# A change to a kernel

A Trainium2 kernel in Tile. Each change is traced through the code before it is run; then its result is given, and at the end why.

## The inputs

From the reference program:

~~~python
D_MODEL = 2048
BATCH = 1
SEQ = 256
DEPTH = 2
CHUNK = 64
N_EVEN = (DEPTH + 1) // 2
N_ODD = DEPTH // 2
D_A = D_MODEL // 2
A_HEADS = 8
A_HEAD_DIM = D_A // A_HEADS
CONV_W = 4
LRU_C = 8.0
D_B = D_MODEL // 2
B_GROUPS = 8
B_GROUP_DIM = D_B // B_GROUPS
B_BLOCK = 128
C_HEADS = 8
C_HEAD_DIM = (D_MODEL // 2) // C_HEADS
D_C = C_HEADS * C_HEAD_DIM
SB_QBLOCK = 128
D_D = D_MODEL // 2
POOL_WINDOWS = (2, 4, 8, 16)
D_GROUPS = len(POOL_WINDOWS)
D_GROUP_DIM = D_D // D_GROUPS
D_FF = -(-8 * D_MODEL // (3 * 256)) * 256
ALPHA = (2 * DEPTH) ** 0.25
BETA = (8 * DEPTH) ** -0.25
EPS = 1e-5
kernel_name = "hybrid_rglru_gmlp_stickbreak_pool_deepnorm"
_first_inputs = setup_inputs
_narrow_inputs = setup_inputs
~~~

The reference program's inputs, by name, type and shape:

~~~text
x: float32 [1, 256, 2048]
c: float32 [1, 2048]
ada_w: float32 [2, 2048, 12288]
ada_b: float32 [2, 12288]
norm_g: float32 [2, 2, 2048]
norm_b: float32 [2, 2, 2048]
ffn_w_gate: float32 [2, 2048, 5632]
ffn_w_up: float32 [2, 2048, 5632]
ffn_w_down: float32 [2, 5632, 2048]
ab_w_in: float32 [1, 2048, 4096]
ab_conv_w: float32 [1, 4, 1024]
ab_conv_b: float32 [1, 1024]
ab_w_r: float32 [1, 8, 128, 128]
ab_b_r: float32 [1, 8, 128]
ab_w_i: float32 [1, 8, 128, 128]
ab_b_i: float32 [1, 8, 128]
ab_lambda: float32 [1, 1024]
ab_vnorm_g: float32 [1, 1024]
ab_vnorm_b: float32 [1, 1024]
ab_w_s: float32 [1, 8, 128, 128]
ab_b_s: float32 [1, 8, 128]
ab_w_out: float32 [1, 2048, 2048]
cd_w_in: float32 [1, 2048, 4096]
cd_w_pool: float32 [1, 4, 256, 256]
cd_pool_scale: float32 [1, 1024]
cd_w_out: float32 [1, 2048, 2048]
~~~

## The kernel

This version passes the check below.

~~~python
from contextlib import ExitStack, nullcontext
import concourse.bass as bass
import concourse.tile as tile
from concourse import bass_utils, mybir
from concourse._compat import with_exitstack
F32 = mybir.dt.float32
F32R = mybir.dt.float32r
AF = mybir.ActivationFunctionType
ALU = mybir.AluOpType
PSUM = bass.MemoryType.PSUM
P = 128
S = 256
D = 2048
KB = D // P
CH = 4
NB = 512
FF = 5632
NPAN = FF // NB
HEADS = 8
ALPHA = 4.0 ** 0.25
EPS = 1e-5
QSCALE = 128.0 ** -0.5
WINDOWS = (2, 4, 8, 16)
RATE_E = 1.0
RAW_GA = (0, 1)
RAW_OUT = (0, 1)
PAD = 16
FOLD = 2
BY_DMA = ('t3', 't4')
_VEC = {}
_off = 0
for _name, _n in (("ng", 48), ("nb", 48), ("cw", 32), ("cb", 8), ("br", 8), ("bi", 8),
                  ("lam", 8), ("bs", 8), ("psc", 8), ("icnt", 16), ("ab", 192)):
    _VEC[_name] = (_off, _off + _n)
    _off += _n
NVEC = _off
@with_exitstack
def trunk_kernel(ctx, tc, I, out):
    nc = tc.nc
    V, A, G, T = nc.vector, nc.scalar, nc.gpsimd, nc.tensor
    def pool(name, bufs, **kw):
        return ctx.enter_context(tc.tile_pool(name=name, bufs=bufs, **kw))
    const = pool("const", 1)
    p_raw = pool("raw", 4)
    p_h = pool("wh", 4)
    p_l = pool("wl", 4)
    p_xs = pool("xs", 4)
    p_res = pool("res", 1)
    p_row = pool("rows", 1)
    p_t = pool("tmp", 2)
    p_d = pool("dram", 2, space=bass.MemoryType.DRAM)
    silc = const.tile([P, D], F32, name="silc")
    nc.sync.dma_start(silc[0:1, :], I["c"])
    vec = const.tile([P, NVEC], F32, name="vec")
    nc.sync.dma_start(vec, I["vec"])
    ident = const.tile([P, P], F32, name="ident")
    negu = const.tile([P, P], F32, name="negu")
    ones = const.tile([P, P], F32, name="ones")
    G.memset(ones, 1.0)
    nones = const.tile([P, P], F32, name="nones")
    G.memset(nones, -1.0)
    mhalf = const.tile([P, 1], F32, name="mhalf")
    G.memset(mhalf, -0.5)
    half = const.tile([P, 1], F32, name="half")
    G.memset(half, 0.5)
    def vc(name, i, n=1):
        a = _VEC[name][0] + i
        return vec[:, a:a + n]
    mark = {"hold": None}
    def after_of(hold):
        return nullcontext() if hold is None else tc.issue_after(hold.ins)
    def split(src, hp, lp, shape, hname, lname):
        h = hp.tile(shape, F32R, name=hname)
        l = lp.tile(shape, F32R, name=lname)
        A.activation(h, src, AF.Copy)
        mark["v"] = V.tensor_tensor(l, src, h, op=ALU.subtract)
        return h, l
    mods = {}
    for l in range(2):
        for s in range(2):
            for nm in ("sc", "sh", "gt"):
                mods[l, s, nm] = const.tile([P, KB], F32, name=f"m{l}{s}{nm}")
    def ada_dot(acc, l, idx, kb):
        w = p_raw.tile([P, D], F32, name="w")
        nc.sync.dma_start(w, I["ada_w"][l, idx, kb])
        with after_of(mark["hold"]):
            for hf in range(2):
                cs = slice(hf * 1024, hf * 1024 + 1024)
                V.scalar_tensor_tensor(w[:, cs], w[:, cs], 1.0, silc[:, cs], op0=ALU.mult, op1=ALU.mult,
                                       accum_out=acc[:, hf:hf + 1])
    def ada_final(acc, l, s, nm, idx, k0, n):
        m = mods[l, s, nm][:, k0:k0 + n]
        V.tensor_tensor(m, acc[:, :, 0], acc[:, :, 1], op=ALU.add)
        bias = vc("ab", (6 * l + idx) * KB + k0, n)
        if nm == "sh":
            V.tensor_tensor(m, m, bias, op=ALU.add)
        else:
            V.scalar_tensor_tensor(m, m, 1.0, bias, op0=ALU.add, op1=ALU.add)
        ln = 2 * l + s - 1
        if nm == "sh" and ln >= 0:
            sc = mods[l, s, "sc"][:, k0:k0 + n]
            t4 = p_t.tile([P, n], F32, name="t4")
            V.tensor_tensor(t4, vc("nb", ln * 16 + k0, n), sc, op=ALU.mult)
            V.tensor_tensor(m, m, t4, op=ALU.add)
            V.tensor_tensor(sc, sc, vc("ng", ln * 16 + k0, n), op=ALU.mult)
    def ada_tiles(l, s, part, q, n=CH):
        for nm, idx in (("sc", 3 * s + 1), ("sh", 3 * s)) if part == "s" else (("gt", 3 * s + 2),):
            acc = p_t.tile([P, n, 2], F32, name="ga")
            for j in range(n):
                ada_dot(acc[:, j], l, idx, n * q + j)
                if j == n - 1:
                    ada_final(acc, l, s, nm, idx, n * q, n)
                yield
    def chain(units):
        for u in units:
            if callable(u):
                u()
            else:
                yield from ada_tiles(*u)
    def drain(gen, n=10 ** 6):
        for _ in range(n):
            if next(gen, 0) == 0:
                return
    def load_raw(src):
        w = p_raw.tile([P, 4, NB], F32, name="w")
        nc.sync.dma_start(w, src)
        return w
    def room_in(*names):
        def get(i):
            pl, name = names[i]
            return pl.tile([P, 2, NB], F32R, name=name)
        return get
    def load_spare(src, tiles):
        w = load_raw(src)
        out_ = []
        for hf in range(2):
            h, l = tiles[2 * hf:2 * hf + 2]
            ws = w[:, 2 * hf:2 * hf + 2]
            A.activation(h, ws, AF.Copy)
            mark["v"] = V.tensor_tensor(l, ws, h, op=ALU.subtract)
            out_.append((h, l))
        return out_
    def load_w(src, hold=None):
        w = load_raw(src)
        with after_of(hold):
            return [split(w[:, 2 * hf:2 * hf + 2], p_h, p_l, [P, 2, NB], "h", "l") for hf in range(2)]
    def products32(bk, x, w, tb, halves, first, last):
        ts = slice(tb * P, tb * P + P)
        for hf in halves:
            for k in (2 * hf, 2 * hf + 1):
                T.matmul(bk, x[:, k, ts], w[:, k], start=first and k == 0, stop=last and k == 3)
    def products(bk, st, hl, tb, halves, first, last):
        xh, xl = st
        ts = slice(tb * P, tb * P + P)
        for hf in halves:
            h, l = hl[hf]
            for j in range(2):
                k = 2 * hf + j
                T.matmul(bk, xh[:, k, ts], h[:, j], start=first and k == 0, stop=False)
                T.matmul(bk, xh[:, k, ts], l[:, j], start=False, stop=False)
                T.matmul(bk, xl[:, k, ts], h[:, j], start=False, stop=last and k == 3)
    psum = {}
    def spread(dst, n, bank, func):
        for i in range(n):
            cs = slice(i * NB, i * NB + NB)
            bk = bank(i)
            T.matmul(bk, ones[0:1, :], dst[0:1, cs], start=True, stop=True)
            A.activation(dst[:, cs], bk, func)
    def open_psum():
        psum["acc"] = pool("psacc", 6, space=PSUM)
        psum["aux"] = pool("psaux", 2, space=PSUM)
    def acc_bank():
        return psum["acc"].tile([P, NB], F32, name="acc")
    def linear(groups, chunks, wsrc, stat, evac, after=None, pump=None, opened=None, close=None,
               raw=None, hold=None, spare=None):
        ng, nch = len(groups), len(chunks)
        total = ng * nch
        tail = 1 if spare is None else 2
        for gi, group in enumerate(groups):
            banks = opened if gi == 0 and opened is not None else {}
            for ci, ch in enumerate(chunks):
                first, last = ci == 0, ci == nch - 1
                left = total - gi * nch - ci
                if first and banks:
                    if last:
                        for tb in range(2):
                            for nb in group:
                                evac(nb, tb, banks[nb, tb])
                    continue
                if close is not None and left == tail + 1 and pump is not None:
                    drain(pump.gen)
                if close is not None and left == tail:
                    rest = chunks[ci:]
                    sts = [stat(gi, c) for c in rest]
                    hls = {nb: [load_spare(wsrc(nb, c), [spare(4 * n + i) for i in range(4)]) if m else load_w(wsrc(nb, c))
                                for m, c in enumerate(rest)] for n, nb in enumerate(group)}
                    def finish(nb, tb):
                        for i in range(tail):
                            products(banks[nb, tb], sts[i], hls[nb][i], tb, range(2), False, i == tail - 1)
                    close(group, finish, banks, evac, tail == 2)
                    break
                st = stat(gi, ch)
                for nb in group:
                    xr = raw(gi, ci, nb) if raw is not None else None
                    held = hold if total - left <= 1 else None
                    hl = load_w(wsrc(nb, ch), held) if xr is None else load_raw(wsrc(nb, ch))
                    flush(mark["v"])
                    for hf in range(2):
                        for tb in range(2):
                            if first and hf == 0:
                                banks[nb, tb] = acc_bank()
                            if xr is None:
                                products(banks[nb, tb], st, hl, tb, (hf,), first, last)
                            else:
                                products32(banks[nb, tb], xr, hl, tb, (hf,), first, last)
                    if last:
                        for tb in range(2):
                            evac(nb, tb, banks[nb, tb])
                    if pump is not None and not (close is not None and left <= tail + 1):
                        mark["hold"] = held
                        pump()
                        mark["hold"] = None
            if after is not None:
                after(gi)
    def xs_split(src):
        return split(src, p_xs, p_xs, [P, CH, S], "xh", "xl")
    def transposed(src, n):
        pt = psum["aux"].tile([P, n, P], F32, name="aux")
        for i in range(n):
            T.transpose(pt[:, i], src[:, i * P:(i + 1) * P], ident)
        return pt
    def rows(l, s):
        rg = p_row.tile([P, D], F32, name="rg")
        nc.sync.dma_start(rg, I["norm_g"][l, s:s + 1, :].partition_broadcast(P))
        rb = p_row.tile([P, D], F32, name="rb")
        nc.sync.dma_start(rb, I["norm_b"][l, s:s + 1, :].partition_broadcast(P))
        return rg, rb
    gates = {}
    def gate_rows(l, s):
        gb = p_row.tile([P, D], F32, name="gb")
        pt = psum["aux"].tile([KB, P], F32, name="aux")
        T.transpose(pt, mods[l, s, "gt"], ident)
        g16 = p_t.tile([KB, P], F32, name="g16")
        A.activation(g16, pt, AF.Copy)
        if l == 0 and s == 0:
            for c in range(4):
                pt = psum["aux"].tile([P, CH, P], F32, name="aux")
                for j in range(CH):
                    k = CH * c + j
                    T.matmul(pt[:, j], ident[0:KB, k:k + 1].to_broadcast([KB, P]), g16, start=True, stop=True)
                A.activation(gb[:, c * NB:c * NB + NB], pt, AF.Copy)
            gates[l, s] = gb
            return
        gd = p_d.tile([1, D], F32, name="gd")
        nc.sync.dma_start(gd.rearrange("o (k p) -> (o k) p", p=P), g16)
        nc.sync.dma_start(gb, gd.partition_broadcast(P))
        gates[l, s] = gb
    def make_resid(x, key, stats):
        def evac(nb, tb, bk, between=None, now=False):
            cs = slice(nb * NB, nb * NB + NB)
            e = p_t.tile([P, NB], F32, name="t512")
            V.tensor_tensor(e, bk, gates[key][:, cs], op=ALU.mult)
            if between is not None:
                between()
            def rest():
                V.scalar_tensor_tensor(x[:, tb, cs], x[:, tb, cs], ALPHA, e, op0=ALU.mult, op1=ALU.add)
                V.bn_stats(stats[tb][:, nb], x[:, tb, cs])
            if now:
                rest()
            else:
                later.append(rest)
        return evac
    later = []
    def flush(behind):
        if later:
            with tc.issue_after(behind.ins):
                for f in later:
                    f()
            later.clear()
    def norm_stats(stats):
        mv = p_t.tile([P, 2], F32, name="mv")
        V.bn_aggr(mv, stats)
        rs = p_t.tile([P, 1], F32, name="rs")
        V.tensor_scalar(rs, mv[:, 1:2], EPS, None, op0=ALU.add)
        G.tensor_tensor(rs, rs, mhalf, op=ALU.pow)
        return mv[:, 0:1], rs
    ENGINES = {nc.vector.engine, nc.scalar.engine, nc.tensor.engine}
    def normalize(l, s, x, stats, group2, src2, once, now=range(4)):
        nl, ns = (l, 1) if s == 0 else (1, 0)
        Gc, Bc = mods[nl, ns, "sc"], mods[nl, ns, "sh"]
        r = {"xs": []}
        def xn(tb, c):
            cs = slice(c * NB, c * NB + NB)
            return V.tensor_scalar(x[:, tb, cs], x[:, tb, cs], *r[tb], op0=ALU.subtract, op1=ALU.mult)
        def affine(hx, tb, c):
            pt = transposed(x[:, tb, c * NB:c * NB + NB], 4)
            for j in range(CH):
                k = 4 * c + j
                if j >= 4:
                    V.tensor_scalar(hx[:, j], pt[:, j], Gc[:, k:k + 1], Bc[:, k:k + 1], op0=ALU.mult, op1=ALU.add)
                else:
                    A.activation(hx[:, j], pt[:, j], AF.Identity, scale=Gc[:, k:k + 1], bias=Bc[:, k:k + 1])
        def halves(hx, tb, c):
            ts = slice(tb * P, tb * P + P)
            h, l_ = r["xs"][c]
            A.activation(h[:, :, ts], hx, AF.Copy)
            r["end"] = V.tensor_tensor(l_[:, :, ts], hx, h[:, :, ts], op=ALU.subtract)
        def chunk(tb, c):
            hx = p_t.tile([P, CH, P], F32, name="t512")
            affine(hx, tb, c)
            halves(hx, tb, c)
        def close(group, finish_, banks, evac, early):
            n0, n1 = group
            with tc.manual_schedule(engines=ENGINES):
                for nb, tb in ((n0, 0), (n1, 0), (n0, 1)) + (() if early else ((n1, 1),)):
                    finish_(nb, tb)
                evac(n0, 0, banks[n0, 0], now=True)
                evac(n1, 0, banks[n1, 0], now=True)
                r[0] = norm_stats(stats[0])
                if early:
                    xn(0, 0)
                    xn(0, 1)
                    evac(n0, 1, banks[n0, 1], now=True)
                else:
                    evac(n0, 1, banks[n0, 1], lambda: xn(0, 0), now=True)
                r["xs"] = [(p_xs.tile([P, CH, S], F32R, name="xh"), p_xs.tile([P, CH, S], F32R, name="xl"))
                           for _ in range(4)]
                ws = {nb: load_raw(src2(nb, 0)) for nb in group2}
                nb2 = r["banks"] = {}
                hx = p_t.tile([P, CH, S], F32, name="hx0", bufs=1)
                affine(hx[:, :, 0:P], 0, 0)
                if early:
                    finish_(n1, 1)
                evac(n1, 1, banks[n1, 1], now=True)
                r[1] = norm_stats(stats[1])
                r["hold"] = xn(1, 0)
                if not early:
                    xn(0, 1)
                xn(1, 1)
                for nb in group2:
                    nb2[nb, 0] = acc_bank()
                    products32(nb2[nb, 0], hx, ws[nb], 0, range(1), True, once)
                    if nb == group2[1]:
                        affine(hx[:, :, P:S], 1, 0)
                    products32(nb2[nb, 0], hx, ws[nb], 0, range(1, 2), True, once)
                if 1 in now:
                    chunk(0, 1)
                for nb in group2:
                    nb2[nb, 1] = acc_bank()
                    products32(nb2[nb, 1], hx, ws[nb], 1, range(2), True, once)
                    if 1 in now and nb == group2[0]:
                        chunk(1, 1)
                halves(hx[:, :, 0:P], 0, 0)
                halves(hx[:, :, P:S], 1, 0)
            for c in (2, 3):
                for tb in range(2):
                    with tc.issue_after(r["end"].ins):
                        xn(tb, c)
                    if c in now:
                        chunk(tb, c)
        r["close"], r["chunk"] = close, chunk
        return r
    def residual(x, rg, rb, part):
        tb = part // 2
        with tc.issue_after(mark["v"].ins):
            for c in (2 * (part % 2), 2 * (part % 2) + 1):
                cs = slice(c * NB, c * NB + NB)
                V.tensor_tensor(x[:, tb, cs], x[:, tb, cs], rg[:, cs], op=ALU.mult)
                V.tensor_tensor(x[:, tb, cs], x[:, tb, cs], rb[:, cs], op=ALU.add)
    def ffn_src(l):
        def src(nb, ch):
            pan, up = divmod(nb, 2)
            return (I["wu"] if up else I["wg"])[l, pan, ch]
        return src
    def product(bk, st, hl, first, last=False):
        xh, xl = st
        for hf in range(2):
            h, l = hl[hf]
            for j in range(2):
                k = 2 * hf + j
                T.matmul(bk, xh[:, k], h[:, j], start=first and k == 0, stop=False)
                T.matmul(bk, xh[:, k], l[:, j], start=False, stop=False)
                T.matmul(bk, xl[:, k], h[:, j], start=False, stop=last and k == 3)
    def put(st, v):
        A.activation(st[0], v, AF.Copy)
        V.tensor_tensor(st[1], v, st[0], op=ALU.subtract)
    def fold_tokens(pool_, xs, room):
        sx = [pool_.tile([P, 3, CH, P], F32R, name=n) for n in ("sxh", "sxl")]
        t0, t1 = slice(0, P), slice(P, S)
        def view(c, ts):
            return xs[c][0][:, :, ts], xs[c][1][:, :, ts]
        a21, a11, s, a = (room[i // 2][:, 2 * (i % 2):2 * (i % 2) + 2].rearrange("p a (c d) -> p (a c) d", d=P) for i in range(4))
        x11, x12, x22, s3 = view(0, t0), view(1, t0), view(1, t1), view(0, t1)
        s1, s2, s4 = ((sx[0][:, i], sx[1][:, i]) for i in range(3))
        V.tensor_tensor(a21, *s3, op=ALU.add)
        V.tensor_tensor(a11, *x11, op=ALU.add)
        V.tensor_tensor(a, *x22, op=ALU.add)
        V.tensor_tensor(s, a21, a, op=ALU.subtract)
        put(s1, s)
        V.tensor_tensor(s, s, a11, op=ALU.subtract)
        put(s2, s)
        V.tensor_tensor(a, *x12, op=ALU.add)
        V.tensor_tensor(a, a, s, op=ALU.add)
        put(s4, a)
        V.tensor_tensor(a21, a11, a21, op=ALU.subtract)
        return x11, x12, x22, s1, s2, s3, s4, a21
    def folded(src, pans, xs, tokens, emit):
        x11, x12, x22, s1, s2, s3, s4, a21 = tokens
        put(s3, a21)
        def halves_of(w):
            return [split(w[:, 2 * hf:2 * hf + 2], p_h, p_l, [P, 2, NB], "h", "l") for hf in range(2)]
        def plain(bks, w, c, first, last):
            hl = halves_of(w)
            for hf in range(2):
                for tb in range(2):
                    products(bks[tb], xs[c], hl, tb, (hf,), first, last)
        def t512(name="t512"):
            return p_t.tile([P, NB], F32, name=name)
        def transient():
            return psum["aux"].tile([P, NB], F32, name="aux")
        done = []
        def flush_panel():
            for f in done:
                f()
            done.clear()
        for pan in pans:
            g, u = 2 * pan, 2 * pan + 1
            b11 = load_raw(src(g, 0))
            b12 = p_row.tile([P, 4, NB], F32, name="rg")
            nc.sync.dma_start(b12, src(u, 0))
            m1 = transient()
            product(m1, x11, halves_of(b11), True, True)
            c11 = t512("sg0")
            A.activation(c11, m1, AF.Copy)
            be, bd = acc_bank(), acc_bank()
            V.tensor_tensor(b11, b11, b12, op=ALU.add)
            b22 = load_raw(src(u, 1))
            if "t3" in BY_DMA:
                G.dma_start(b12, src(u, 1), accum_op=ALU.add)
            plain((be, bd), load_raw(src(u, 2)), 2, True, False)
            flush_panel()
            m5 = transient()
            product(m5, s1, halves_of(b11), True, True)
            t = p_row.tile([P, 4, NB], F32, name="rb")
            V.tensor_tensor(t, b11, b22, op=ALU.add)
            m6 = transient()
            product(m6, s2, halves_of(t), True, True)
            if "t4" in BY_DMA:
                G.dma_start(t, src(g, 1), accum_op=ALU.add)
            c21 = t512("sg1")
            V.tensor_tensor(c21, c11, m6, op=ALU.add)
            c12 = t512()
            V.tensor_tensor(c12, m5, c21, op=ALU.subtract)
            bb, ba = acc_bank(), acc_bank()
            plain((bb, ba), load_raw(src(g, 2)), 2, True, False)
            if "t3" not in BY_DMA:
                V.tensor_tensor(b12, b12, b22, op=ALU.add)
            product(be, s4, halves_of(b22), False)
            m7 = transient()
            product(m7, s3, halves_of(b12), True, True)
            V.tensor_tensor(c21, c21, m7, op=ALU.add)
            c22 = t512()
            V.tensor_tensor(c22, c12, m7, op=ALU.subtract)
            plain((be, bd), load_raw(src(u, 3)), 3, False, True)
            V.tensor_tensor(c12, c12, be, op=ALU.add)
            V.tensor_tensor(c22, c22, bd, op=ALU.add)
            b21 = load_raw(src(g, 1))
            product(bb, x12, halves_of(b21), False)
            if "t4" not in BY_DMA:
                V.tensor_tensor(t, t, b21, op=ALU.add)
            product(ba, x22, halves_of(t), False)
            plain((bb, ba), load_raw(src(g, 3)), 3, False, True)
            for tb, (sg, up, bk) in enumerate(((c11, c12, bb), (c21, c22, ba))):
                V.tensor_tensor(sg, sg, bk, op=ALU.add)
                A.activation(sg, sg, AF.Silu)
                V.tensor_tensor(sg, sg, up, op=ALU.mult)
                done.append(lambda pan=pan, tb=tb, sg=sg: emit(pan, tb, sg))
        flush_panel()
    def ffn(l, ln, resid, x, pump, passes, finish):
        xs = ln["xs"]
        with tc.tile_pool(name=f"hid{l}", bufs=1) as p_hid:
            hid = [p_hid.tile([P, CH, S], F32, name=f"hid{c}") for c in range(NPAN)]
            sil = {}
            def slot(pan):
                return pan if passes is None else (pan - 1) % NPAN
            def evac_gu(nb, tb, bk, part=None):
                pan, up = divmod(nb, 2)
                if not up:
                    sg = p_t.tile([P, NB], F32, name=f"sg{tb}")
                    if part is None:
                        A.activation(sg, bk, AF.Silu)
                    else:
                        V.tensor_tensor(sg, part, bk, op=ALU.add)
                        A.activation(sg, sg, AF.Silu)
                    sil[tb] = sg
                    return
                sg = sil[tb]
                if part is None:
                    V.tensor_tensor(sg, sg, bk, op=ALU.mult)
                else:
                    V.tensor_tensor(part, part, bk, op=ALU.add)
                    V.tensor_tensor(sg, sg, part, op=ALU.mult)
                emit(pan, tb, sg)
            def emit(pan, tb, sg):
                pt = transposed(sg, 4)
                nc.any.tensor_copy(hid[slot(pan)][:, :, tb * P:(tb + 1) * P], pt)
            src = ffn_src(l)
            p0 = 0
            if passes is not None:
                p0 = 5
                groups = [(2 * p, 2 * p + 1) for p in range(p0)]
                def part(nb, tb):
                    return hid[nb][:, 2 * tb:2 * tb + 2].rearrange("p a b -> p (a b)")
                def stash(nb, tb, bk):
                    A.activation(part(nb, tb), bk, AF.Copy)
                def add(nb, tb, bk):
                    V.tensor_tensor(part(nb, tb), part(nb, tb), bk, op=ALU.add)
                def final(nb, tb, bk):
                    evac_gu(nb, tb, bk, part(nb, tb))
                for ch in range(4):
                    linear(groups, (ch,), src, lambda gi, c: xs[c], (stash, add, add, final)[ch],
                           pump=passes[ch] if ch < 3 else pump, opened=ln["banks"] if ch == 0 else None, hold=ln["hold"] if ch == 0 else None)
                    if ch < 3:
                        drain_all(passes[ch])
            p1 = FOLD if l else NPAN
            parts = {gi: range(4 * gi // min(4, p1 - p0), 4 * (gi + 1) // min(4, p1 - p0)) for gi in range(min(4, p1 - p0))}
            def after(gi):
                for part in parts.get(gi, ()):
                    resid(part)
                if l and gi == 0:
                    tokens.extend(fold_tokens(p_hid, xs, hid[9:11]))
            tokens = []
            linear([(2 * p, 2 * p + 1) for p in range(p0, p1)], range(4), src, lambda gi, ch: xs[ch], evac_gu,
                   after=after, pump=pump if l == 0 else None, opened=ln["banks"] if p0 == 0 else None,
                   hold=ln["hold"] if p0 == 0 else None)
            if p1 < NPAN:
                folded(src, range(p1, NPAN), xs, tokens, emit)
            rg, rb = rows(l, 1)
            if l == 0:
                gate_rows(l, 1)
            else:
                pump = Hook(pump, {18: lambda: gate_rows(l, 1)})
            stats = [p_t.tile([P, 4, 6], F32, name=f"st{tb}") for tb in range(2)]
            res, close = finish(stats, rg, rb)
            linear([(0, 1), (2, 3)], range(NPAN), lambda nb, ch: I["wd"][l, nb, ch],
                   lambda gi, ch: xs_split(hid[slot(ch)]), make_resid(x, (l, 1), stats),
                   pump=pump, close=close, spare=room_in(*((p_hid, f"hid{i}") for i in range(8))))
        return res
    def out_proj(l, y, x, w, pump, room, now=range(4)):
        late_rows = []
        if l:
            gate_rows(l, 0)
        stats = [p_t.tile([P, 4, 6], F32, name=f"st{tb}") for tb in range(2)]
        ys = {}
        def stat(gi, ch):
            if ch not in ys:
                ys[ch] = xs_split(y[ch])
            return ys[ch]
        nxt = ffn_src(l)
        ln = normalize(l, 0, x, stats, (0, 1), nxt, l == 0, now)
        linear([(0, 1), (2, 3)], (2, 3, 0, 1), lambda nb, ch: w[nb, ch], stat, make_resid(x, (l, 0), stats), pump=pump,
               close=ln["close"], spare=room_in(*room) if room else None,
               raw=lambda gi, ci, nb: y[(2, 3, 0, 1)[ci]] if l == 0 and gi == 0 and 2 * ci + nb in RAW_OUT else None)
        def resid(part):
            if part == 0:
                late_rows.extend(rows(l, 0))
            residual(x, *late_rows, part)
        return ln, resid
    def lru_rate():
        n = HEADS
        lam = vc("lam", 0, n)
        w = const.tile([P, 7, n], F32, name="lru")
        ab, gs, s1, s2, pl, rate, decay = (w[:, i] for i in range(7))
        V.scalar_tensor_tensor(ab, lam, -1.0, lam, op0=ALU.mult, op1=ALU.max)
        A.activation(gs, ab, AF.Sigmoid, scale=-1.0)
        V.tensor_scalar(s1, gs, -1.0, 2.0, op0=ALU.mult, op1=ALU.add)
        V.reciprocal(s1, s1)
        V.tensor_tensor(s1, s1, gs, op=ALU.mult)
        V.tensor_tensor(s2, s1, s1, op=ALU.mult)
        V.tensor_scalar(pl, s2, 1.0 / 17, None, op0=ALU.mult)
        for k in (15, 13, 11, 9, 7, 5, 3):
            V.scalar_tensor_tensor(pl, pl, 1.0 / k, s2, op0=ALU.add, op1=ALU.mult)
        V.scalar_tensor_tensor(pl, pl, 1.0, s1, op0=ALU.add, op1=ALU.mult)
        V.tensor_scalar(ab, lam, -1.0, 0.0, op0=ALU.mult, op1=ALU.max)
        V.tensor_scalar(pl, pl, 8.0, None, op0=ALU.mult)
        V.scalar_tensor_tensor(rate, ab, 4.0, pl, op0=ALU.mult, op1=ALU.add)
        V.tensor_scalar(decay, rate, -2.0, None, op0=ALU.mult)
        return rate, decay
    def mixer_ab(pump):
        with ExitStack() as st:
            p1 = st.enter_context(tc.tile_pool(name="ab1", bufs=1))
            y = [p1.tile([P, CH, S], F32, name=f"y{c}") for c in range(4)]
            scr = p_res.tile([P, 2, D], F32, name="x")
            vg = scr[:, 0].rearrange("p (a b) -> p a b", a=2)
            wri = scr[:, 1].rearrange("p (g h e) -> p g h e", g=2, h=HEADS)
            wst = p1.tile([P, HEADS, P], F32, name="wst")
            rg = p_row.tile([P, 1024], F32, name="rg")
            rb = p_row.tile([P, 1024], F32, name="rb")
            ug = p1.tile([P, 2, 1024], F32, name="ug")
            vst = [p_t.tile([P, 2, 6], F32, name=f"vs{tb}") for tb in range(2)]
            xat, xs = {}, []
            src = lambda nb, ch: I["w_ab"][nb, ch]
            xa_sb = [y[j].rearrange("p (t a) b -> p t (a b)", t=2) for j in range(2)]
            dst = {7: vg[:, :, NB:], 4: ug[:, :, 0:NB], 5: ug[:, :, NB:]}
            with tc.tile_pool(name="pshead", bufs=1, space=PSUM) as p8, tc.tile_pool(name="hraw", bufs=3) as p_hr:
                head = [(nb, tb) for nb in (0, 1, 6) for tb in range(2)]
                banks = {k: p8.tile([P, NB], F32, name=f"hd{k[0]}{k[1]}") for k in head}
                def stream(nb, ch):
                    hl = load_w(src(nb, ch))
                    for tb in range(2):
                        bk = p8.tile([P, NB], F32, name=f"hs{tb}")
                        products(bk, xs[ch], hl, tb, range(2), True, True)
                        d = dst[nb][:, tb]
                        if ch == 0:
                            A.activation(d, bk, AF.Copy)
                        else:
                            V.tensor_tensor(d, d, bk, op=ALU.add)
                        if ch == 3:
                            A.activation(d, d, AF.Gelu_apprx_tanh)
                spread(silc, 4, lambda i: p8.tile([P, NB], F32, name=f"hs{i % 2}"), AF.Silu)
                for kb in range(KB):
                    ch, k = divmod(kb, CH)
                    xt = y[ch]
                    ada = ada_tiles(0, 0, "s", kb, 1)
                    if kb == 0:
                        drain(ada)
                    if kb == 4:
                        rate = lru_rate()
                    if k == 0:
                        nc.sync.dma_start(xt, I["xT"][:, 4 * ch:4 * ch + 4])
                    w = p_hr.tile([P, 3, NB], F32, name="w")
                    nc.sync.dma_start(w, I["w_hd"][kb])
                    drain(ada)
                    sc, sh = (mods[0, 0, n][:, kb:kb + 1] for n in ("sc", "sh"))
                    V.tensor_scalar(xt[:, k], xt[:, k], sc, sh, op0=ALU.mult, op1=ALU.add)
                    for i, (nb, tb) in enumerate(head):
                        T.matmul(banks[nb, tb], xt[:, k, tb * P:tb * P + P], w[:, i // 2], start=kb == 0, stop=kb == KB - 1)
                    if k == 3:
                        xs.append(xs_split(xt))
                    elif ch > 0:
                        stream((7, 4, 5)[k], ch - 1)
                nc.sync.dma_start(ident, I["ident"])
                nc.sync.dma_start(negu, I["negu"])
                nc.sync.dma_start(rg[0:1, :], I["vn_g"])
                nc.sync.dma_start(rb[0:1, :], I["vn_b"])
                for row in (rg, rb):
                    spread(row, 2, lambda i: p8.tile([P, NB], F32, name=f"hs{i % 2}"), AF.Copy)
                for nb, tb in head:
                    if nb < 2:
                        A.activation(xa_sb[nb][:, tb], banks[nb, tb], AF.Copy)
                    else:
                        A.activation(vg[:, tb, 0:NB], banks[nb, tb], AF.Gelu_apprx_tanh)
                for nb in (7, 4, 5):
                    stream(nb, 3)
                    pump()
                nc.sync.dma_start(wri[:, 0], I["w_r"])
                nc.sync.dma_start(wri[:, 1], I["w_i"])
                nc.sync.dma_start(wst, I["w_s"])
                G.memset(wst[64:P, :, 0:64], 0.0)
            open_psum()
            p2 = st.enter_context(tc.tile_pool(name="ab2", bufs=1))
            def rg_lru(j):
                xa = xat[j]
                xc = p2.tile([P, CH, S], F32, name="xc")
                for i in range(CH):
                    h = 4 * j + i
                    A.activation(xc[:, i], xa[:, i, 0:S], AF.Identity, scale=vc("cw", h), bias=vc("cb", h))
                    for k in range(1, 4):
                        V.scalar_tensor_tensor(xc[:, i], xa[:, i, k:k + S], vc("cw", 8 * k + h), xc[:, i],
                                               op0=ALU.mult, op1=ALU.add)
                rt = p2.tile([P, CH, S], F32, name="rt")
                ii = p2.tile([P, CH, S], F32, name="ii")
                ra = p2.tile([P, CH, S], F32, name="ra")
                for i in range(CH):
                    h = 4 * j + i
                    pr = psum["aux"].tile([P, 2, S], F32, name="aux")
                    for g in range(2):
                        T.matmul(pr[:, g], wri[:, g, h], xc[:, i], start=True, stop=True)
                    A.activation(rt[:, i], pr[:, 0], AF.Sigmoid, bias=vc("br", h))
                    end = A.activation(ii[:, i], pr[:, 1], AF.Sigmoid, bias=vc("bi", h))
                with tc.issue_after(end.ins):
                    for i in range(CH):
                        h = 4 * j + i
                        A.activation(ra[:, i], rt[:, i], AF.Exp, scale=rate[1][:, h:h + 1])
                        A.activation(rt[:, i], rt[:, i], AF.Tanh, scale=rate[0][:, h:h + 1])
                V.tensor_tensor(ii, ii, xc, op=ALU.mult)
                A.activation(rt, rt, AF.Sqrt)
                V.scalar_tensor_tensor(rt, ra, 1.0, rt, op0=ALU.add, op1=ALU.mult)
                V.tensor_tensor(ii, ii, rt, op=ALU.mult)
                for i in range(CH):
                    V.tensor_tensor_scan(y[j][:, i], ra[:, i], ii[:, i], 0.0, op0=ALU.mult, op1=ALU.add)
            def evac(nb, tb, bk):
                j = nb - 2
                ts = slice(tb * P, tb * P + P)
                e = p_t.tile([P, NB], F32, name="t512")
                A.activation(e, bk, AF.Gelu_apprx_tanh)
                pt = transposed(e, 4)
                V.tensor_tensor(y[j][:, :, ts], y[j][:, :, ts], pt, op=ALU.mult)
            def spatial(j):
                for tb in range(2):
                    pt = psum["aux"].tile([P, CH, P], F32, name="aux")
                    for i in range(CH):
                        g = 4 * j + i
                        T.matmul(pt[:, i], wst[:, g], vg[:, tb, g * P:(g + 1) * P], start=True, stop=True)
                    e = p_t.tile([P, CH, P], F32, name="t512")
                    for i in range(CH):
                        g = 4 * j + i
                        V.scalar_tensor_tensor(e[:, i], pt[:, i], vc("bs", g), ug[:, tb, g * P:(g + 1) * P],
                                               op0=ALU.add, op1=ALU.mult)
                    pt = transposed(e.rearrange("p a b -> p (a b)"), 4)
                    A.activation(y[2 + j][:, :, tb * P:(tb + 1) * P], pt, AF.Copy)
            def conv_in(j):
                xat[j] = p2.tile([P, CH, 3 + S], F32, name=f"xat{j}")
                G.memset(xat[j][:, :, 0:3], 0.0)
                for tb in range(2):
                    pt = transposed(xa_sb[j][:, tb], 4)
                    A.activation(xat[j][:, :, 3 + tb * P:3 + tb * P + P], pt, AF.Copy)
            def v_norm():
                for tb in range(2):
                    for j in range(2):
                        V.bn_stats(vst[tb][:, j], vg[:, tb, j * NB:(j + 1) * NB])
                    mean, rs = norm_stats(vst[tb])
                    V.scalar_tensor_tensor(vg[:, tb], vg[:, tb], mean, rg, op0=ALU.subtract, op1=ALU.mult)
                    V.scalar_tensor_tensor(vg[:, tb], vg[:, tb], rs, rb, op0=ALU.mult, op1=ALU.add)
            todo = {1: lambda: (conv_in(0), conv_in(1)), 2: lambda: rg_lru(0), 4: v_norm,
                    5: lambda: (spatial(0), spatial(1)), 6: lambda: rg_lru(1)}
            count = [0]
            def pump2():
                count[0] += 1
                pump()
                if count[0] in todo:
                    todo[count[0]]()
            linear([(2, 3)], (2, 3, 0, 1), src, lambda gi, ch: xs[ch], evac, pump=pump2,
                   raw=lambda gi, ci, nb: y[2 + ci] if ci < 2 and 2 * ci + nb - 2 in RAW_GA else None)
            x = p_res.tile([P, 2, D], F32, name="x")
            nc.sync.dma_start(x, I["x"])
            return x, out_proj(0, y, x, I["w_ab_out"], pump, (), (0,))
    def mixer_cd(ln, x, resid, pump):
        xs = ln["xs"]
        with tc.tile_pool(name="cd1", bufs=1) as p1, tc.tile_pool(name="cd2", bufs=2) as p2:
            y = [p1.tile([P, CH, S], F32, name=f"y{c}") for c in range(4)]
            qt, kt, vt, late = {}, {}, {}, []
            rows_ = {}
            def load_pool():
                wp = p_row.tile([P, 4, 2, S], F32, name="rg")
                nc.sync.dma_start(wp, I["w_pool"])
                rows_["wp"] = wp
                rows_["v"] = p_row.tile([P, 2, 2, NB], F32, name="rb")
            pt_ = {}
            def pooling(j):
                px = pt_[j]
                for i in range(2):
                    g = 2 * j + i
                    w = WINDOWS[g]
                    src = px[:, 2 * i:2 * i + 2]
                    cur = src
                    sh = 1
                    while sh < w:
                        nx = p2.tile([P, 2, PAD + S], F32, name="win")
                        V.tensor_tensor(nx[:, :, 2 * sh - 1:], cur[:, :, 2 * sh - 1:],
                                        cur[:, :, sh - 1:PAD + S - sh], op=ALU.add)
                        cur = nx
                        sh *= 2
                    pp = p2.tile([P, 2, S], F32, name="pp")
                    V.scalar_tensor_tensor(pp, cur[:, :, PAD:], 1.0 / w, src[:, :, PAD:], op0=ALU.mult, op1=ALU.subtract)
                    n = w - 1
                    for k in range(2):
                        V.tensor_tensor(pp[:, k, 0:n], cur[:, k, PAD:PAD + n], vc("icnt", 0, n), op=ALU.mult)
                    V.tensor_tensor(pp[:, :, 0:n], pp[:, :, 0:n], src[:, :, PAD:PAD + n], op=ALU.subtract)
                    pr = psum["aux"].tile([P, 2, S], F32, name="aux")
                    for e in range(2):
                        for k in range(2):
                            T.matmul(pr[:, e], rows_["wp"][:, g, k, e * P:(e + 1) * P], pp[:, k], start=k == 0, stop=k == 1)
                    for e in range(2):
                        A.activation(y[2 + j][:, 2 * i + e], pr[:, e], AF.Copy, scale=vc("psc", 2 * g + e))
            def attention(j, hs):
                Q, K, VT = qt[j], kt[j], vt[j]
                zs, bs = [], []
                for i in hs:
                    pz = psum["aux"].tile([P, 384], F32, name="aux")
                    T.matmul(pz[:, 0:S], K[:, i, 0:P], Q[:, i], start=True, stop=True)
                    T.matmul(pz[:, S:384], K[:, i, P:S], Q[:, i, P:S], start=True, stop=True)
                    z = p2.tile([P, 384], F32, name="z")
                    A.activation(z, pz, AF.Copy)
                    th = p2.tile([P, 384], F32, name="th")
                    A.activation(th, z, AF.Tanh, scale=0.5)
                    V.scalar_tensor_tensor(th, th, -1.0, th, op0=ALU.mult, op1=ALU.max)
                    zs.append(z)
                    bs.append(th)
                for n, i in enumerate(hs):
                    z, sp = zs[n], bs[n]
                    A.activation(sp, sp, AF.Ln, scale=0.5, bias=half)
                    V.scalar_tensor_tensor(sp, z, 0.0, sp, op0=ALU.max, op1=ALU.subtract)
                    mask(sp)
                    pz = psum["aux"].tile([P, 384], F32, name="aux")
                    T.matmul(pz[:, 0:P], negu, sp[:, 0:P], start=True, stop=True)
                    T.matmul(pz[:, P:S], negu, sp[:, P:S], start=True, stop=False)
                    T.matmul(pz[:, P:S], nones, sp[:, S:384], start=False, stop=True)
                    T.matmul(pz[:, S:384], negu, sp[:, S:384], start=True, stop=True)
                    V.tensor_tensor(z, z, pz, op=ALU.add)
                for n, i in enumerate(hs):
                    w = zs[n]
                    A.activation(w, w, AF.Exp)
                    mask(w)
                    o = psum["aux"].tile([P, S], F32, name="aux")
                    T.matmul(o[:, 0:P], VT[:, 0, i * P:(i + 1) * P], w[:, 0:P], start=True, stop=True)
                    T.matmul(o[:, P:S], VT[:, 0, i * P:(i + 1) * P], w[:, P:S], start=True, stop=False)
                    T.matmul(o[:, P:S], VT[:, 1, i * P:(i + 1) * P], w[:, S:384], start=False, stop=True)
                    A.activation(y[j][:, i], o, AF.Copy)
            def mask(t):
                for c in (0, S):
                    G.affine_select(t[:, c:c + P], t[:, c:c + P], pattern=[[1, P]], compare_op=ALU.is_gt, fill=0.0,
                                    base=0, channel_multiplier=-1)
            def evac(nb, tb, bk):
                kind, j = divmod(nb, 2)
                ts = slice(tb * P, tb * P + P)
                if kind == 2:
                    if tb == 0:
                        vt[j] = rows_["v"][:, j]
                    A.activation(vt[j][:, tb], bk, AF.Copy)
                    if tb == 1:
                        late.append(("a", j))
                    return
                e = p_t.tile([P, NB], F32, name="t512")
                if kind == 0:
                    A.activation(e, bk, AF.Copy, scale=QSCALE)
                else:
                    A.activation(e, bk, AF.Copy)
                pt = transposed(e, 4)
                if kind == 3:
                    if tb == 0:
                        pt_[j] = p1.tile([P, CH, PAD + S], F32, name=f"pt{j}")
                        G.memset(pt_[j][:, :, 0:PAD], 0.0)
                    V.tensor_copy(pt_[j][:, :, PAD + tb * P:PAD + tb * P + P], pt)
                    if tb == 1:
                        late.append(("p", j))
                else:
                    dst, nm = (qt, "q") if kind == 0 else (kt, "k")
                    if tb == 0:
                        dst[j] = p1.tile([P, CH, S], F32, name=f"{nm}t{j}")
                    V.tensor_copy(dst[j][:, :, ts], pt)
            def after(gi):
                n = count[0]
                if gi == 0:
                    load_pool()
                    todo.update({n + 2: lambda: pooling(0), n + 5: lambda: pooling(1), **{n + 7 + i: (lambda i=i: resid(i)) for i in range(4)}})
                elif gi == 1:
                    todo.update({n + 1: lambda: attention(0, (0, 1)), n + 4: lambda: attention(0, (2, 3))})
                else:
                    attention(1, (0, 1))
                    attention(1, (2, 3))
            todo, count = {}, [0]
            def pump2():
                count[0] += 1
                pump()
                if count[0] in todo:
                    todo[count[0]]()
            linear([(6, 7), (0, 2, 4), (1, 3, 5)], range(4), lambda nb, ch: I["w_cd"][nb, ch],
                   lambda gi, ch: xs[ch], evac, after=after, pump=pump2, opened=ln["banks"], hold=ln["hold"])
            return out_proj(1, y, x, I["w_cd_out"], pump, [(p1, n) for n in ("y0", "y1", "y2", "y3", "qt0", "qt1", "kt0", "kt1")])
    class Hook:
        def __init__(self, pump, todo):
            self.gen, self.pump, self.todo, self.count = pump.gen, pump, todo, 0
        def __call__(self):
            self.count += 1
            self.pump()
            if self.count in self.todo:
                self.todo[self.count]()
    class Pump:
        def __init__(self, units, rate):
            self.gen, self.rate, self.owed = chain(units), rate, 0.0
        def __call__(self):
            self.owed += self.rate
            while self.owed >= 1:
                drain(self.gen, 1)
                self.owed -= 1
    def drain_all(p):
        drain(p.gen)
    G1, G2, S2 = ([(0, "g", q) for q in range(4)], [(1, "g", q) for q in range(4)], [(1, "s", q) for q in range(4)])
    S1 = [(0, "s", q) for q in range(4)]
    def units(l, *lists):
        return [(l,) + u for li in lists for u in li]
    early = Pump(units(0, G1) + [lambda: gate_rows(0, 0)] + units(0, S2[:1]), RATE_E)
    rest = Pump(units(0, G2) + units(1, S1, G1), 0.65)
    late = Pump(units(1, S2), 0.84)
    last = Pump(units(1, G2), 1.0)
    x, (ln, resid) = mixer_ab(early)
    drain_all(early)
    def next_chunk(q):
        return Pump(units(0, S2[q:q + 1]) + [lambda: (ln["chunk"](0, q), ln["chunk"](1, q))], 1.0)
    mid = [next_chunk(q) for q in (1, 2, 3)]
    def finish0(stats, rg, rb):
        n = normalize(0, 1, x, stats, (6, 7), lambda nb, ch: I["w_cd"][nb, ch], False)
        return (n, lambda part: residual(x, rg, rb, part)), n["close"]
    ln1, resid = ffn(0, ln, resid, x, rest, mid, finish0)
    drain_all(rest)
    ln2, resid = mixer_cd(ln1, x, resid, late)
    drain_all(late)
    def finish1(stats, rg, rb):
        def tail(tb):
            mean, rs = norm_stats(stats[tb])
            cols = [slice(c * NB, c * NB + NB) for c in range(4)]
            for c, cs in enumerate(cols):
                V.scalar_tensor_tensor(x[:, tb, cs], x[:, tb, cs], mean, rg[:, cs], op0=ALU.subtract, op1=ALU.mult)
                if c:
                    finish(tb, rs, cols[c - 1])
            finish(tb, rs, cols[3])
        def finish(tb, rs, cs):
            V.scalar_tensor_tensor(x[:, tb, cs], x[:, tb, cs], rs, rb[:, cs], op0=ALU.mult, op1=ALU.add)
            nc.sync.dma_start(out[tb * P:(tb + 1) * P, cs], x[:, tb, cs])
        def close(group, finish_, banks, evac, early):
            n0, n1 = group
            with tc.manual_schedule(engines=ENGINES):
                for tb in range(2):
                    for nb in group:
                        finish_(nb, tb)
                evac(n0, 0, banks[n0, 0], now=True)
                evac(n1, 0, banks[n1, 0], now=True)
                tail(0)
                evac(n0, 1, banks[n0, 1], now=True)
                evac(n1, 1, banks[n1, 1], now=True)
                tail(1)
        return None, close
    ffn(1, ln2, resid, x, last, None, finish1)
    drain_all(last)
def _layout(i):
    import numpy as np
    f = {k: np.asarray(v) for k, v in i.items()}
    def wt(w):
        k, n = w.shape
        return w.reshape(k // 512, 4, P, n // NB, NB).transpose(3, 0, 2, 1, 4)
    def cols(v):
        return v.reshape(-1, P).T
    r = {"c": f["c"]}
    r["ada_w"] = f["ada_w"].transpose(0, 2, 1).reshape(2, 6, KB, P, D)
    ng, nb_ = f["norm_g"].reshape(4, D)[:3], f["norm_b"].reshape(4, D)[:3]
    icnt = np.broadcast_to((np.float32(1.0) / np.arange(1, 17, dtype=np.float32))[None], (P, 16))
    r["vec"] = np.concatenate(
        [cols(ng), cols(nb_), cols(f["ab_conv_w"]), cols(f["ab_conv_b"]), cols(f["ab_b_r"]),
         cols(f["ab_b_i"]), cols(f["ab_lambda"]), cols(f["ab_b_s"]), cols(f["cd_pool_scale"]), icnt, cols(f["ada_b"])], axis=1)
    r["ident"] = np.eye(P, dtype=np.float32)
    r["negu"] = -np.tril(np.ones((P, P), np.float32))
    x = f["x"][0]
    r["x"] = x.reshape(2, P, D).transpose(1, 0, 2)
    r["xT"] = x.T.reshape(KB, P, S).transpose(1, 0, 2)
    r["norm_g"], r["norm_b"] = f["norm_g"], f["norm_b"]
    r["vn_g"], r["vn_b"] = f["ab_vnorm_g"], f["ab_vnorm_b"]
    r["w_r"] = f["ab_w_r"][0].transpose(1, 0, 2)
    r["w_i"] = f["ab_w_i"][0].transpose(1, 0, 2)
    r["w_s"] = f["ab_w_s"][0].transpose(2, 0, 1)
    r["w_pool"] = f["cd_w_pool"][0].reshape(4, 2, P, 256).transpose(2, 0, 1, 3)
    wi = f["ab_w_in"][0]
    r["w_hd"] = np.concatenate([wi[:, :1024], wi[:, 3072:3584]], axis=1).reshape(KB, P, 3, NB)
    r["w_ab"], r["w_ab_out"] = wt(f["ab_w_in"][0]), wt(f["ab_w_out"][0])
    r["w_cd"], r["w_cd_out"] = wt(f["cd_w_in"][0]), wt(f["cd_w_out"][0])
    for n, s in (("wg", "ffn_w_gate"), ("wu", "ffn_w_up"), ("wd", "ffn_w_down")):
        r[n] = np.stack([wt(f[s][0]), wt(f[s][1])])
    return {k: np.ascontiguousarray(v) for k, v in r.items()}
def kernel(**inputs):
    import concourse.bacc as bacc
    arrays = _layout(inputs)
    nc = bacc.Bacc("TRN2", target_bir_lowering=False, num_devices=1, dynamic_dma_scratch_size=1024)
    aps = {n: nc.dram_tensor(f"in_{n}", a.shape, mybir.dt.from_np(a.dtype), kind="ExternalInput").ap()
           for n, a in arrays.items()}
    out = nc.dram_tensor("out_y", (S, D), F32, kind="ExternalOutput").ap()
    with tile.TileContext(nc) as tc:
        trunk_kernel(tc, aps, out)
    r = bass_utils.run_bass_kernel_spmd(nc, [{f"in_{n}": a for n, a in arrays.items()}], core_ids=[0])
    return r.results[0]["out_y"].reshape(1, S, D)
~~~

## The check

Each version is built for the chip and then run in the instruction-level simulator with its race detector on. The run must end, and the outputs must be finite and agree with the reference within bounds. A version can fail by a data race, a semaphore race, a deadlock, NaN or inf, wrong values, a read of memory that it has not written, or a refusal by the build. The simulator fills memory that was never written with NaN and refuses most reads of bytes that still belong to an earlier tile. Tile gives a tile its slot at its first write; tiles of one tag take their slots in the order in which the code first writes them, while other ready work may be reordered; a deadlock over slots is found when the kernel is built. The race detector takes semaphore waits and drains, with what follows from them, as order. Queue order serves between TensorE's matmuls and transposes, except in the row-tile case below; on another engine it does not order a compute instruction's write after an earlier compute instruction's read, whatever the distance. It also counts as data races, when nothing orders them, two engines on one PSUM bank and 32-partition quadrant, reads included; two matmuls from different row tiles of one tiling mode into one bank and quadrant; and two Pool instructions in which different Q7 cores both read or both write the same 16 partitions, the cores being counted from each operand's start partition. A wait on an engine's compute instruction covers its earlier compute instructions. Most reads of SBUF or PSUM bytes last written under another tensor's name are refused, padding included.

## Change 1, to the kernel above

~~~diff
--- before.py
+++ after.py
@@ -288,7 +288,7 @@
     def normalize(l, s, x, stats, group2, src2, once, now=range(4)):
         nl, ns = (l, 1) if s == 0 else (1, 0)
         Gc, Bc = mods[nl, ns, "sc"], mods[nl, ns, "sh"]
-        r = {"xs": []}
+        r = {"xs": [], "hold": None}
         def xn(tb, c):
             cs = slice(c * NB, c * NB + NB)
             return V.tensor_scalar(x[:, tb, cs], x[:, tb, cs], *r[tb], op0=ALU.subtract, op1=ALU.mult)
@@ -331,13 +331,17 @@
                 affine(hx[:, :, 0:P], 0, 0)
                 if early:
                     finish_(n1, 1)
+                else:
+                    xn(0, 1)
+                    for nb in group2:
+                        nb2[nb, 0] = acc_bank()
+                        products32(nb2[nb, 0], hx, ws[nb], 0, range(2), True, once)
                 evac(n1, 1, banks[n1, 1], now=True)
                 r[1] = norm_stats(stats[1])
-                r["hold"] = xn(1, 0)
-                if not early:
-                    xn(0, 1)
-                xn(1, 1)
-                for nb in group2:
+                if early:
+                    r["hold"] = xn(1, 0)
+                    xn(1, 1)
+                for nb in group2 if early else ():
                     nb2[nb, 0] = acc_bank()
                     products32(nb2[nb, 0], hx, ws[nb], 0, range(1), True, once)
                     if nb == group2[1]:
@@ -345,6 +349,10 @@
                     products32(nb2[nb, 0], hx, ws[nb], 0, range(1, 2), True, once)
                 if 1 in now:
                     chunk(0, 1)
+                if not early:
+                    xn(1, 0)
+                    xn(1, 1)
+                    affine(hx[:, :, P:S], 1, 0)
                 for nb in group2:
                     nb2[nb, 1] = acc_bank()
                     products32(nb2[nb, 1], hx, ws[nb], 1, range(2), True, once)
@@ -740,6 +748,9 @@
         with tc.tile_pool(name="cd1", bufs=1) as p1, tc.tile_pool(name="cd2", bufs=2) as p2:
             y = [p1.tile([P, CH, S], F32, name=f"y{c}") for c in range(4)]
             qt, kt, vt, late = {}, {}, {}, []
+            upper = p1.tile([P, 2, P], F32, name="upper")
+            G.memset(upper, 3.4028234e38)
+            G.affine_select(upper, upper, pattern=[[0, 2], [1, P]], compare_op=ALU.is_gt, fill=0.0, base=0, channel_multiplier=-1)
             rows_ = {}
             def load_pool():
                 wp = p_row.tile([P, 4, 2, S], F32, name="rg")
@@ -808,9 +819,8 @@
                     T.matmul(o[:, P:S], VT[:, 1, i * P:(i + 1) * P], w[:, S:384], start=False, stop=True)
                     A.activation(y[j][:, i], o, AF.Copy)
             def mask(t):
-                for c in (0, S):
-                    G.affine_select(t[:, c:c + P], t[:, c:c + P], pattern=[[1, P]], compare_op=ALU.is_gt, fill=0.0,
-                                    base=0, channel_multiplier=-1)
+                d = t.rearrange("p (a b) -> p a b", b=P)[:, 0:3:2]
+                V.tensor_tensor(d, d, upper, op=ALU.min)
             def evac(nb, tb, bk):
                 kind, j = divmod(nb, 2)
                 ts = slice(tb * P, tb * P + P)
~~~

### Trace

**Step 1. Hunks in order.**
- `r = {"xs": [], "hold": None}` gives the dictionary a default entry.
- In `close`, the `not early` path gains `xn(0, 1)` and the tb=0 products into two "acc" banks, before `evac(n1, 1, ...)`.
- `xn(1, 0)`, `xn(1, 1)` and the old tb=0 loop become `early` only.
- The `not early` path runs `xn(1, 0)`, `xn(1, 1)` and `affine(hx[:, :, P:S], 1, 0)` after the `now` test.
- `mixer_cd` gains `upper`, [128, 2, 128] fp32 in pool `cd1`, written by Pool.
- `mask` becomes one Vector `min` over columns 0:128 and 256:384 instead of two Pool `affine_select` calls.

**Step 2. Which calls take which path?**
`close(..., tail == 2)` sets `early`, and `tail = 1 if spare is None else 2`. `out_proj(0, ..., (), (0,))` passes an empty `room`, so `spare` is None and `early` is False. `out_proj(1, ...)` and layer 0's `ffn` pass spare rooms, so they are early; `finish1` has its own `close`. In the early path the Vector order is still `xn(1, 0)`, `xn(1, 1)`, then the old loop over `group2`. That path is unchanged, and the new path runs once, with `group2 = (0, 1)`, `once = True`, `now = (0,)`.

**Step 3. Does `xn(0, 1)` read finished data?**
It needs `r[0]` and x[:, 0, 512:1024]. `r[0] = norm_stats(stats[0])` follows the evacuations of (2,0) and (3,0). Blocks 0 and 1 were evacuated in group 0; their deferred `rest` functions are run by `flush(mark["v"])` at group 1's first load. So all four tb=0 statistics are present. For tb=1, `evac(n1, 1, ..., now=True)` and `r[1]` still precede `xn(1, 0)`. Both normalizations come after their statistics.

**Step 4. Are there enough PSUM banks for the earlier `acc_bank()` calls?**
Tag "acc" has 6 slots. Group (0,1) took four and released them. Group (2,3) holds four: (2,0), (3,0), (2,1), (3,1). The first two are already evacuated when `nb2[0,0]` is written. Even with all four held, two slots remain for `nb2[0,0]` and `nb2[1,0]`. `nb2[0,1]` and `nb2[1,1]` come after all four evacuations. The most live at once is six, so no slot wait can close a cycle. The "aux" tag has two slots, and `affine` writes and reads one tile per call.

**Step 5. Are the products still right?**
`products32(nb2[nb, 0], hx, ws[nb], 0, range(2), True, once)` runs k = 0,1,2,3: start at k=0, stop at k=3 as `once` is True. The old two calls covered the same k. It reads hx[:, k, 0:128], written by `affine(hx[:, :, 0:P], 0, 0)`. The tb=1 loop reads hx[:, k, 128:256], written by the moved `affine(..., 1, 0)`, which is now before that loop and after `xn(1, 0)`. Each group has its own bank, so one start cannot clear another's bits, the rule of the Trainium skill's PSUM page. The final `halves` calls find both parts of `hx` written.

**Step 6. Can the fixed order on Vector, Scalar and TensorE cycle?**
TensorE: four finishes, the transposes of (0,0), eight products, the transposes of (1,0), eight products. Vector: evac (2,1) with `xn(0,0)` between, `xn(0,1)`, evac (3,1), stats, `xn(1,0)`, `xn(1,1)`. Scalar: the affine copies for tb=0, then tb=1. The tb=0 transposes wait on `xn(0,0)`, which waits on finishes already ahead on TensorE. The tb=1 transposes wait on `xn(1,0)`, which waits on evac (3,1), whose bank was finished before the products. Every wait points backwards.

**Step 7. Who uses a None hold?**
`ffn` passes `ln["hold"]`; in `linear` it reaches `after_of(held)` directly and through `mark["hold"]`. `nullcontext() if hold is None` accepts it. Without the extra edge, the weight splits and `ada_dot` instructions may be placed earlier, but data and slot dependencies still bind them. Raw slots: the two `ws` tiles occupy two of four until the tb=1 products, leaving two to rotate. What is lost is an order for speed.

**Step 8. Does chunk 1 come out right later?**
With `now = (0,)`, `chunk(0, 1)` and `chunk(1, 1)` run from `next_chunk(1)`. Both `xn(0, 1)` and `xn(1, 1)` have run exactly once by then, and the `c in (2, 3)` loop is unchanged. No column block is normalized twice.

**Step 9. Does `upper` fit?**
The tile adds 1,024 bytes. In bytes: const 12,832; raw 32,768; wh and wl 32,768; xs 32,768; res 16,384; rows 24,576; tmp about 18,304; together 170,400. `cd1`: y 16,384, pt 8,704, q and k 16,384, making 41,472. `cd2`: 14,592. That is 226,464, and 227,488 with `upper`. Layer 1's `hid` pool sits on the same base with 45,056 + 12,288, a total of 227,744, and it fits in the passing kernel. The new peak lies below that one.

**Step 10. What does `upper` hold, and is it legal?**
`memset` covers all 256 columns; 3.4028234e38 rounds to the largest finite fp32. The select's pattern [[0, 2], [1, P]] with multiplier -1 gives j - p for both blocks, so j > p keeps the maximum and the rest is 0. Each Pool core handles its own 16 partitions in both instructions, and Tile places the wait. The Vector reader depends on the select.

**Step 11. Is `min` the same as the select?**
It equals the old mask only for values at or above zero where j <= p. First use: `sp` is max(z, 0) minus Ln(0.5|tanh(z/2)| + 0.5). The argument is at most 1, so the logarithm is at most zero apart from table error, and sp is softplus(z), nonnegative. A rounding negative would stay at rounding size. Second use: w = exp(...) is nonnegative, and even an infinity below the diagonal becomes 0. Above the diagonal, min with the maximum returns the value itself. The two masks agree here because both operands are nonnegative.

**Step 12. Shape and engine of the new `min`.**
[128, 384] becomes [128, 3, 128]; `0:3:2` picks blocks 0 and 2, columns 0:128 and 256:384, matching `upper`. Dim 0 alone gives the partitions. Both SBUF inputs start at partition 0, so the quadrant hazard on the Trainium skill's VectorE page does not arise. Output and first input coincide element for element, and `tensor_tensor` has no two-port mode that would split the pattern. The tiles are fully written by the preceding `scalar_tensor_tensor` or `activation`. The following matmuls depend on the Vector write instead of Pool's.

**Step 13. Weighing.**
No fault was found. The riskiest new access is the in-place `min` on `sp` and `w`, closed by their sign: softplus in `V.scalar_tensor_tensor(sp, z, 0.0, sp, op0=ALU.max, op1=ALU.subtract)` and `A.activation(w, w, AF.Exp)`. The earlier bank use is closed by six "acc" slots. Residual doubt is over the builder's acceptance of the stepped slice and the zero-step pattern. The forecast is a pass.

Verdict before the run: it passes the check (chance of passing: 88 in 100).

### Result

The version passed the check. It also gave the right result on a Trainium2 chip.

## Why change 1 passed

A near version produced NaN or inf:

~~~text
NonfiniteError: upper_7966 has 32768 nonfinite elements, 100%
~~~

From that version to this one:

~~~diff
--- before.py
+++ after.py
@@ -750,5 +750,5 @@
             qt, kt, vt, late = {}, {}, {}, []
             upper = p1.tile([P, 2, P], F32, name="upper")
-            G.memset(upper, float("inf"))
+            G.memset(upper, 3.4028234e38)
             G.affine_select(upper, upper, pattern=[[0, 2], [1, P]], compare_op=ALU.is_gt, fill=0.0, base=0, channel_multiplier=-1)
             rows_ = {}
~~~

The change is right because `min` against `upper` reproduces the old select. Where j <= p the entry is 0 and the operand is nonnegative: softplus from `V.scalar_tensor_tensor(sp, z, 0.0, sp, op0=ALU.max, op1=ALU.subtract)`, or the result of `A.activation(w, w, AF.Exp)`. Elsewhere the entry exceeds any value met, so `V.tensor_tensor(d, d, upper, op=ALU.min)` returns the operand.

The easiest place to break was the entry that lets values through. The passing line is `G.memset(upper, 3.4028234e38)`, whose constant rounds to the largest finite fp32. The near version differs only in `float("inf")`. Its message counts 32768 nonfinite elements, 100%, which is 128 partitions times 2 times 128 columns. The whole tile was therefore nonfinite, the state just after the memset and before `affine_select` zeroes j <= p. The check rejected a nonfinite value in an intermediate tile, which `affine_select` reads; that comes from the message, and the check's wording lists NaN or inf as a failure. Whether the infinite fill would give wrong results on a chip is not run; by the arithmetic of `min`, harm is unlikely.

In `close`, the earlier banks fit the six "acc" slots, and `affine(hx[:, :, P:S], 1, 0)` precedes the tb=1 products.

The trace in hindsight. One detail of step 3 is false: block 0's deferred `rest` functions are run by `flush(mark["v"])` at block 1's load in group 0's last chunk, and only block 1's wait for group 1's first load; its conclusion stands, since both come before `close`. Steps 10 and 11 decide the case: the first establishes that the fill is finite, the second that both masked operands are nonnegative. Step 10 states the finiteness without saying that an infinite fill would fail the check, and the last step ranks the sign of the operands as the risk instead. Recounts hold: the space sums give 227,488 against 227,744 bytes, live "acc" banks are at most six, and TensorE runs eight products per token block. The pass settles the doubts of the last step about the stepped slice `[:, 0:3:2]` and the zero-step pattern `[[0, 2], [1, P]]`. No step rests on left-out lines.

To carry over. When a select is replaced by `min` against a mask tile, check that the operand is nonnegative where the mask is 0, and that the pass-through value is finite, since this check can reject infinity even in an intermediate tile.
